# A change to a kernel

A Trainium2 kernel in raw Bass. Each change is traced through the code before it is run; then its result is given, and at the end why.

## The inputs

From the reference program:

~~~python
D_MODEL = 1024
BATCH = 1
SEQ = 1024
DEPTH = 1
DEC_BATCH = 8
DEC_SEQ = 16
PAST_LEN = 512
CHUNK = 64
MIX_W = D_MODEL // 2
N_BRANCH = 4
CONV_W = 4
EPS = 1e-6
S5_GROUP = 16
S5_GROUPS = MIX_W // S5_GROUP
S5_STATE = 64
GDN_HEADS = 4
GDN_DK = MIX_W // GDN_HEADS
GDN_DV = MIX_W // GDN_HEADS
LRU_BLOCKS = 8
LRU_BW = MIX_W // LRU_BLOCKS
LRU_C = 8.0
SSD_HEADS = 8
SSD_HEADDIM = MIX_W // SSD_HEADS
SSD_GROUPS = 2
SSD_STATE = 128
SSD_CONV_DIM = MIX_W + 2 * SSD_GROUPS * SSD_STATE
N_EXPERTS = 16
N_EXPERT_GROUPS = 4
EXPERTS_PER_GROUP = N_EXPERTS // N_EXPERT_GROUPS
TOP_K = 2
D_EXPERT = D_MODEL // 2
MOE_BLOCK = 128
IN_SPLITS = (MIX_W, 3 * MIX_W, MIX_W, GDN_HEADS, GDN_HEADS, MIX_W, MIX_W, MIX_W, SSD_CONV_DIM, SSD_HEADS, N_BRANCH * D_MODEL)
IN_COLS = sum(IN_SPLITS)
kernel_name = 'hybrid_streaming_encoder_step'
~~~

## The kernel

This version passes the check below. Parts that the changes do not touch are left out, as marked.

~~~python
from contextlib import ExitStack
import numpy as np
import concourse.bass as bass
from concourse import mybir
F32 = mybir.dt.float32
ALU = mybir.AluOpType
ACT = mybir.ActivationFunctionType
AX = mybir.AxisListType
P = 128
D = 1024
KD = D // P
NP_TOK, NSEQ, SLEN = 1024, 8, 16
T = NP_TOK + NSEQ * SLEN
N3 = T // 3
NT = T // P
MIX = D // 2
KM = MIX // P
GH, SH = 4, 8
NE = 16
EPS = 1e-6
CW = 3 + NP_TOK + NSEQ * (3 + SLEN)
TWO_PI_HI = 6.28125
TWO_PI_LO = float(2 * np.pi - 6.28125)
ROUND = 12582912.0
CST = {}
def _cst(name, n):
    CST[name] = (sum(v[1] for v in CST.values()), n)
_cst("ident", P); _cst("ones", P); _cst("level", 7 * P)
_cst("neg_prompt", P); _cst("neg_sample", P); _cst("last", P); _cst("row", NSEQ); _cst("eps", 1); _cst("tri", 16)
NCST = sum(v[1] for v in CST.values())
VEC = {}
def _vec(name, n):
    VEC[name] = (sum(v[1] for v in VEC.values()), n)
# ... lines 34 to 38 left out
NVEC = sum(v[1] for v in VEC.values())
def plan_tiles():
# ... lines 41 to 45 left out
    def merge(k):
        return [x for m in range(KD) for x in (("gate%d" % k, m, 0), ("br%d" % k, m, 1))]
# ... lines 48 to 58 left out
    names += merge(0)
    names += [("out", m, m % 2) for m in range(KD)]
    names += [("ss_moe", 0, 0)]
    for e in range(NE):
        names += [x for m in range(4) for x in (("hg%d" % e, m, 0), ("hu%d" % e, m, 1))]
        names += [("down%d" % e, m, m % 2) for m in range(KD)]
    names += [("ss_final", 0, 0)]
    count, at = [0, 0], {}
    for name, m, s in names:
        at[(name, m)] = (s, count[s])
        count[s] += 1
    return at
FILL = plan_tiles()
def plan_loads():
    loads = [("ada", g, g % 2) for g in range(12)]
    def add(*names):
        for a, g in names:
            loads.append((a, g, (len(loads)) % 2))
    add(("qkv", 0), ("qkv", 1), ("qkv", 2), ("zb", 0), ("gdn_state", 0))
    def merge(k):
        add(("gate%d" % k, 0), ("br%d" % k, 0), ("gate%d" % k, 1))
# ... lines 80 to 84 left out
    add(("ua", 0), ("s5_bc", 0), ("glu", 0))
    merge(0)
    add(("out", 0), ("out", 1))
    for e in range(NE):
        loads += [("hg%d" % e, 0, 0), ("hu%d" % e, 0, 1), ("down%d" % e, 0, 2)]
    return loads
LOADS = plan_loads()
SLOT = {(a, g): s for a, g, s in LOADS}
# ... lines 93 to 99 left out
def last_reader(a, g):
    if a in ("ada", "gdn_state", "ssd_state", "lru_w", "s5_bc"):
        return None
    if a.startswith("down") or a.startswith("br"):
        return (a, KD - 1)
    if a == "glu":
        return (a, 3)
    return (a, 4 * g + 3)
def build(nc, A):
    with ExitStack() as ctx:
        def sb(name, shape):
            return ctx.enter_context(nc.sbuf_tensor(name, shape, F32))
        def sem(name):
            return ctx.enter_context(nc.semaphore(name))
# ... lines 114 to 117 left out
        cond = sb("cond", [P, 72])
        rows = sb("rows", [P, T])
        hist = sb("hist", [P, 24 * 24])
        hist_out = sb("hist_out", [P, 24 * 27])
        s5c = sb("s5c", [P, 16 * 36])
        s5x = sb("s5x", [P, 2 * 16 * 8])
        s5_out = sb("s5_out", [P, 2 * 16 * 9])
        lru_out = sb("lru_out", [P, 4 * 9])
        lruc = sb("lruc", [P, 32])
        wrows = sb("wrows", [P, KD * 16])
        wrouter = sb("wrouter", [P, KD * 16])
        small = sb("small", [P, 512])
        ARENA = 46080
        arena = sb("arena", [P, ARENA])
        psum = ctx.enter_context(nc.psum_tensor("psum", [P, 8 * 512], F32))
        def cut(start, n):
            assert start + n <= ARENA
            return arena[:, start:start + n]
        W = [cut(0, 4096), cut(4096, 4096), cut(31232, 4096)]
        HT = cut(8192, KD * T).rearrange("p (k t) -> p k t", k=KD)
        Y = cut(17408, KM * T).rearrange("p (k t) -> p k t", k=KM)
        R0 = 22016
        MRG0 = 36864
        merged = cut(MRG0, KD * T).rearrange("p (k t) -> p k t", k=KD)
        X = cut(R0, KD * T).rearrange("p (k t) -> p k t", k=KD)
        def bank(b, n=512, w=1):
            return psum[:, 512 * b:512 * b + n]
        def pset(s):
            return psum[:, 1536 * s:1536 * (s + 1)].rearrange("p (b c) -> p b c", b=3)[:, :, 0:N3]
        def tri3(ap):
            return ap.rearrange("p (b c) -> p b c", b=3)
        def c_(name, a=0, n=None):
            o, w = CST[name]
            return cst[:, o + a:o + a + (w if n is None else n)]
        def v_(name, a=0, n=1):
            return vec[:, VEC[name][0] + a:VEC[name][0] + a + n]
        ident, ones = c_("ident"), c_("ones")
        mod3 = mod[:, :].rearrange("p (m s) -> p m s", s=9)
        amul3 = amul[:, :].rearrange("p (w m s) -> p w m s", w=2, s=9)
        def seqs(ap):
            return ap[:, NP_TOK:T].rearrange("p (b t) -> p b t", t=SLEN)
        s_const = sem("s_const"); s_x = sem("s_x"); s_xr = sem("s_xr")
        s_w = [sem("s_w%d" % i) for i in range(3)]
        s_fill = [sem("s_fillA"), sem("s_fillB")]
        s_free = [sem("s_freeA"), sem("s_freeB")]
        s_dve = sem("s_dve"); s_act = sem("s_act")
        s_phase = sem("s_phase")
# ... lines 165 to 178 left out
        a_mag = sem("a_mag"); a_th = sem("a_th"); a_sin = sem("a_sin"); a_bs = sem("a_bs"); a_bt = sem("a_bt")
        a_btc = sem("a_btc"); a_u = sem("a_u"); a_x = sem("a_x"); a_y = sem("a_y"); a_ys = sem("a_ys")
        a_yd = sem("a_yd"); a_g = sem("a_g"); a_gs = sem("a_gs")
        m_r = sem("m_r"); m_sc = sem("m_sc"); m_gate = sem("m_gate"); m_gt = sem("m_gt"); m_gtc = sem("m_gtc")
        m_gb = sem("m_gb"); m_gbc = sem("m_gbc"); m_sg = sem("m_sg"); m_hid = sem("m_hid")
        class Steps:
            def __init__(self, eng, own):
                self.eng, self.own, self.n = eng, own, {}
# ... lines 187 to 189 left out
            def then(self, ins, s=None):
                s = self.own if s is None else s
                self.tell(ins, s)
                self.eng.wait_ge(s, self.n[s.name])
        def end_phase(eng, n):
            eng.drain().then_inc(s_phase, 1)
            eng.wait_ge(s_phase, 3 * (n + 1))
        def wait_fill(eng, name, m):
            s, k = FILL[(name, m)]
            eng.wait_ge(s_fill[s], k + 1)
            return s
        def freed(eng, name, m):
            s, k = FILL[(name, m)]
            eng.wait_ge(s_free[s], k + 1)
        def wait_load(eng, a, g):
            s = SLOT[(a, g)]
            eng.wait_ge(s_w[s], 16 * slot_count(a, g))
            return W[s]
        block = ctx.enter_context(nc.Block())
        tmp0 = 35840
        QKV = cut(R0, 12 * T).rearrange("p (m t) -> p m t", m=12)
# ... lines 211 to 218 left out
        XBC = cut(R0, 8 * T).rearrange("p (m t) -> p m t", m=8)
# ... lines 220 to 226 left out
        XF = cut(R0, 4 * T).rearrange("p (m t) -> p m t", m=4)
        cb_l = [cut(Rl, CW), cut(Rl + CW + 1, CW)]
        lt = [cut(Rl + 2400 + i * T, T) for i in range(6)]
        U = XF
        sCOS, sSIN = cut(Rl, T), cut(Rl + T, T)
        st = [cut(Rl + (2 + i) * T, T) for i in range(6)]
        sBT = cut(Rl + 8 * T, 1024)
        sMASK = rows[:, :]
        hid = cut(35328, KM * T).rearrange("p (k t) -> p k t", k=KM)
        E0 = 35328 + 4 * T
        sq_e = [cut(E0, T), cut(E0 + T, T)]
        rs_e, rt_e = cut(E0 + 2 * T, T), cut(E0 + 3 * T, T)
        sg = sq_e
        gbc = [rs_e, rt_e]
        gateT = cut(E0 + 4 * T, T)
        G0 = 35328
        res_tmp = cut(E0 + 5 * T, P)
        cmpA, cmpB = cut(E0, 576), cut(E0 + 576, 576)
        scores, rsel, rank, top, rw, gates = [cut(G0 + 144 * i, 144) for i in range(6)]
        grp = cut(G0 + 144 * 6, 36 * 4)
        mg_sig = [cut(R0, T), cut(R0 + T, T)]
        mg_tmp = cut(R0 + 2 * T, T)
        colG, colE, colB = small[:, 0:80], small[:, 96:112], small[:, 112:116]
# ... lines 250 to 255 left out
        def hd(ap, h):
            return ap.rearrange("p (h t) -> p h t", h=h)
        def over(ap, n):
            return ap.unsqueeze(2).to_broadcast([ap.shape[0], ap.shape[1], n])
# ... lines 260 to 276 left out
        def pe_tile(pe, name, m, w, src, K):
            s, k = FILL[(name, m)]
            if k >= 1:
                pe.wait_ge(s_free[s], k)
            for n in range(3):
                for kk in range(K):
                    last = nc.tensor.matmul(pset(s)[:, n, :], w[:, kk, :], src[:, kk, n * N3:(n + 1) * N3],
                                            start=(kk == 0), stop=(kk == K - 1))
            last.then_inc(s_fill[s], 1)
# ... lines 286 to 300 left out
        def act_sumsq(act, name, m, sq, srcs):
            for q, src in zip(sq_no[(name, m)], srcs):
                if q >= 2:
                    act.wait_ge(*sq_reader[q - 2])
                nc.scalar.activation(sq[q % 2], src, ACT.Square).then_inc(s_sq, 1)
        def act_root(St, name, m, dst, scale):
            s = wait_fill(St.eng, name, m)
            if root_no[(name, m)] >= 1:
                St.eng.wait_ge(s_recip, root_no[(name, m)])
            nc.scalar.activation(tri3(dst), pset(s), ACT.Sqrt, bias=c_("eps"), scale=scale).then_inc(s_free[s], 1)
        def dve_recip(V, name, m, rs, rt):
            freed(V.eng, name, m)
            V.then(nc.vector.reciprocal(rs, rt), s_recip)
# ... lines 314 to 340 left out
        def dve_conv(V, n, c, dst, wname, wt, ntile, bias=None):
# ... lines 342 to 360 left out
        MERGES = [1, 3, 2, 0]
# ... lines 362 to 389 left out
        def dve_residual(V, name, m, gate, tmp):
# ... lines 391 to 399 left out
            nc.vector.tensor_tensor(t, ps[:, 2, NP_TOK - 2 * N3:N3].rearrange("p (b t) -> p b t", t=SLEN),
                                    over(g[:, 1:9], SLEN), ALU.mult).then_inc(s_free[s], 1)
            freed(V.eng, name, m)
            V.then(nc.vector.tensor_tensor(seqs(x), seqs(x), t, ALU.add))
        LEV = [7] * 8 + [4]
        LEV0 = [7 * c for c in range(9)]
        NC7 = NT - 1
        @block.sync
        def _(sp):
            for dst, name in ((cst, "cst"), (vec, "vec"), (cond, "cT"), (hist, "hist"), (wrows, "wrows"), (wrouter, "wrouter")):
                sp.dma_start(dst[:, :], A[name]).then_inc(s_const, 16)
            sp.dma_start(X, A["xT"]).then_inc(s_x, 16)
            before = {}
            for a, g, s in LOADS:
                if s == 2 and s not in before:
                    sp.wait_ge(s_phase, 3 * 14)
                if s in before:
                    pa, pg = before[s]
                    if pa == "ada":
                        sp.wait_ge(s_ada, pg + 1)
                    elif pa == "gdn_state":
                        sp.wait_ge(c_ss, NC7)
                        sp.dma_start(A["gdn_p"], cS).then_inc(s_pstate, 16)
                        sp.wait_ge(c_ss, NC7 + GH)
# ... lines 424 to 435 left out
                    else:
                        f, k = FILL[last_reader(pa, pg)]
                        sp.wait_ge(s_fill[f], k + 1)
                sp.dma_start(W[s], A[a][g]).then_inc(s_w[s], 16)
                before[s] = (a, g)
                if a == "out" and g == 1:
                    sp.wait_ge(s_phase, 3 * 14)
                    sp.dma_start(X, A["xT"]).then_inc(s_xr, 16)
            sp.wait_ge(s_phase, 3 * 18)
            sp.dma_start(A["yT"], HT).then_inc(s_out, 16)
            for name, t in (("hist_out", hist_out), ("s5_out", s5_out), ("lru_out", lru_out)):
                sp.dma_start(A[name], t[:, :]).then_inc(s_out, 16)
            sp.wait_ge(s_out, 16 * 4)
        @block.tensor
        def _(pe):
# ... lines 451 to 673 left out
            wr = wrouter[:, :].rearrange("p (k c) -> p k c", k=KD)
            for c in range(NT):
                for k in range(KD):
                    last = nc.tensor.matmul(bank(6)[:, 16 * c:16 * c + 16], HT[:, k, c * P:(c + 1) * P], wr[:, k, :],
                                            start=(k == 0), stop=(k == KD - 1))
            last.then_inc(m_r, 1)
            pe.wait_ge(m_gate, 1)
            for c in range(NT):
                last = nc.tensor.transpose(psum[0:16, P * c:P * (c + 1)], gates[:, 16 * c:16 * c + 16], ident)
            last.then_inc(m_gt, 1)
            end_phase(pe, 15)
            for e in range(NE):
                wg = wait_load(pe, "hg%d" % e, 0).rearrange("p (m k c) -> p m k c", m=4, k=KD)
                wu = wait_load(pe, "hu%d" % e, 0).rearrange("p (m k c) -> p m k c", m=4, k=KD)
                for n in range(3):
                    b = 3 * e + n
                    if b >= 2:
                        pe.wait_ge(m_gbc, b - 1)
                    nc.tensor.matmul(bank(6 + b % 2)[:, 0:N3], ident[0:16, e:e + 1].to_broadcast([16, P]),
                                     gateT[0:16, n * N3:(n + 1) * N3], start=True, stop=True).then_inc(m_gb, 1)
                for m in range(4):
                    pe_tile(pe, "hg%d" % e, m, wg[:, m], HT, KD)
                    pe_tile(pe, "hu%d" % e, m, wu[:, m], HT, KD)
                pe.wait_ge(m_hid, 4 * (e + 1))
                wd = wait_load(pe, "down%d" % e, 0).rearrange("p (m k c) -> p m k c", m=8, k=KM)
                for m in range(KD):
                    pe_tile(pe, "down%d" % e, m, wd[:, m], hid, KM)
            end_phase(pe, 16)
            pe_sumsq(pe, "ss_final", 0, sq_e)
            end_phase(pe, 17)
        @block.scalar
        def _(act):
            S = Steps(act, s_act)
            act.wait_ge(s_const, 16 * 6)
            act.wait_ge(s_x, 16)
            S.then(nc.scalar.activation(cond[:, :], cond[:, :], ACT.Silu), s_cond)
# ... lines 710 to 828 left out
            act_sumsq(act, "ss_moe", 0, sq_e, [X[:, k, :] for k in range(KD)])
            act_root(S, "ss_moe", 0, rt_e, 1.0 / D)
            act.wait_ge(m_r, 1)
            nc.scalar.activation(scores, bank(6)[:, 0:144], ACT.Sigmoid).then_inc(m_sc, 1)
            end_phase(act, 15)
            for e in range(NE):
                for n in range(3):
                    b = 3 * e + n
                    act.wait_ge(m_gb, b + 1)
                    if e >= 2:
                        act.wait_ge(m_hid, 4 * (e - 1))
                    nc.scalar.activation(gbc[e % 2][:, n * N3:(n + 1) * N3], bank(6 + b % 2)[:, 0:N3],
                                         ACT.Copy).then_inc(m_gbc, 1)
                for m in range(4):
                    s = wait_fill(act, "hg%d" % e, m)
                    if 4 * e + m >= 2:
                        act.wait_ge(m_hid, 4 * e + m - 1)
                    nc.scalar.activation(tri3(sg[m % 2]), pset(s), ACT.Silu).then_inc(s_free[s], 1)
            end_phase(act, 16)
            act_sumsq(act, "ss_final", 0, sq_e, [X[:, k, :] for k in range(KD)])
            act_root(S, "ss_final", 0, rt_e, 1.0 / D)
            end_phase(act, 17)
        @block.vector
        def _(dve):
            V = Steps(dve, s_dve)
            tt, ts, stt = nc.vector.tensor_tensor, nc.vector.tensor_scalar, nc.vector.scalar_tensor_tensor
            dve.wait_ge(s_const, 16 * 6)
            dve.wait_ge(s_ada, 12)
            V.then(tt(mod3, bank(6)[:, 0:432].rearrange("p (m s) -> p m s", s=9), over(v_("b_ada", 0, 48), 9), ALU.add))
# ... lines 858 to 1144 left out
            end_phase(dve, 13)
            dve.wait_ge(s_xr, 16)
            for m in range(KD):
                dve_residual(V, "out", m, 16, hid[:, 0, :])
            end_phase(dve, 14)
            dve_recip(V, "ss_moe", 0, rs_e, rt_e)
            V.rs = rs_e
            dve_norm(V, X, HT, amul3[:, 1], mod3[:, 24:32, :])
            dve.wait_ge(m_sc, 1)
            V.then(tt(hd(rsel, 9), hd(scores, 9), by(v_("rbias", 0, NE), 9), ALU.add))
            def ranks(dst, src, n):
                s4 = src.rearrange("p (n j) -> p n j", j=4)
                si, sj = s4.unsqueeze(2).to_broadcast([P, n, 4, 4]), s4.unsqueeze(3).to_broadcast([P, n, 4, 4])
# ... lines 1158 to 1163 left out
                V.then(tt(cmpA[:, 0:16 * n], cmpA[:, 0:16 * n], cmpB[:, 0:16 * n], ALU.add))
                V.then(nc.vector.reduce_sum(dst.rearrange("p (n j) -> p n j", j=4), ca, axis=AX.X))
            ranks(rank, rsel, 36)
            V.then(ts(top, rank, 1.5, None, ALU.is_lt))
            V.then(tt(rw, top, rsel, ALU.mult))
            V.then(nc.vector.reduce_sum(grp[:, 0:36], rw.rearrange("p (n j) -> p n j", j=4), axis=AX.X))
            ranks(grp[:, 36:72], grp[:, 0:36], 9)
            V.then(ts(grp[:, 36:72], grp[:, 36:72], 0.5, None, ALU.is_lt))
            V.then(tt(rw, scores, top, ALU.mult))
            V.then(tt(hd(rw, 36), hd(rw, 36), over(grp[:, 36:72], 4), ALU.mult))
            V.then(nc.vector.reduce_sum(grp[:, 72:81], hd(rw, 9), axis=AX.X))
            V.then(nc.vector.reciprocal(grp[:, 72:81], grp[:, 72:81]))
            V.then(tt(hd(gates, 9), hd(rw, 9), over(grp[:, 72:81], NE), ALU.mult), m_gate)
            dve.wait_ge(m_gt, 1)
            V.then(nc.vector.tensor_copy(gateT[0:16, :], psum[0:16, 0:T]), m_gtc)
            end_phase(dve, 15)
            for e in range(NE):
                dve.wait_ge(m_gbc, 3 * (e + 1))
                for m in range(4):
                    freed(dve, "hg%d" % e, m)
                    s = wait_fill(dve, "hu%d" % e, m)
                    tt(tri3(hid[:, m, :]), tri3(sg[m % 2]), pset(s), ALU.mult).then_inc(s_free[s], 1)
                    freed(dve, "hu%d" % e, m)
                    V.then(tt(hid[:, m, :], hid[:, m, :], gbc[e % 2], ALU.mult), m_hid)
                for m in range(KD):
                    dve_residual(V, "down%d" % e, m, 40, res_tmp)
            end_phase(dve, 16)
            dve_recip(V, "ss_final", 0, rs_e, rt_e)
            for k in range(KD):
                V.then(stt(out=HT[:, k, :], in0=X[:, k, :], scalar=v_("norm_final", k), in1=rs_e, op0=ALU.mult, op1=ALU.mult))
            end_phase(dve, 17)
def _outs():
    return {"yT": (P, KD, T), "hist_out": (P, 24 * 27), "s5_out": (P, 288), "lru_out": (P, 36),
            "gdn_p": (P, 512), "gdn_s": (P, 4096), "ssd_p": (P, 512), "ssd_s": (P, 4096)}
def _constants():
    c = np.zeros((P, NCST), np.float32)
    def put(name, a):
        o, w = CST[name]
        c[:, o:o + w] = a
# ... lines 1203 to 1209 left out
    put("last", np.broadcast_to(t % SLEN == SLEN - 1, (P, P)))
    put("row", s // SLEN == np.arange(NSEQ)[None, :])
    put("eps", EPS)
    j, i = np.arange(16) // 4, np.arange(16) % 4
    put("tri", np.broadcast_to(i < j, (P, 16)))
    return c
def _pack(w):
    k, m = w.shape[0] // P, w.shape[1] // P
    per = 32 // k
    a = w.reshape(k, P, m, P).transpose(2, 1, 0, 3).reshape(m // per, per, P, k, P)
    return np.ascontiguousarray(a.transpose(0, 2, 1, 3, 4)).reshape(m // per, P, 4096)
def kernel(**inputs):
# ... lines 1222 to 1232 left out
    arr = {"cst": _constants()}
# ... lines 1234 to 1238 left out
    def put(name, a):
        o, w = VEC[name]
        vec[:a.shape[0], o:o + w] = a
    for n, src in (("norm_mix", "norm_mix_w"), ("norm_moe", "norm_moe_w"), ("b_ada", "b_ada"), ("s5_d", "s5_d"),
                   ("gdn_norm", "gdn_norm_w"), ("lru_conv_b", "lru_conv_b"), ("lru_b_a", "lru_b_a"),
                   ("lru_b_x", "lru_b_x"), ("lru_lambda", "lru_lambda"), ("ssd_conv_b", "ssd_conv_b"),
                   ("ssd_norm", "ssd_norm_w"), ("s5_re", "s5_a_re"), ("s5_im", "s5_a_im")):
        put(n, cols(i[src][0].reshape(-1)))
    put("norm_final", cols(i["norm_final_w"]))
    for n, src in (("gdn_conv", "gdn_conv_w"), ("lru_conv", "lru_conv_w"), ("ssd_conv", "ssd_conv_w")):
# ... lines 1249 to 1256 left out
    for n, src in (("s5_x0r", "state_s5_re"), ("s5_x0i", "state_s5_im")):
# ... lines 1258 to 1264 left out
        arr[n] = _pack(w[:, o[n]:o[n] + width])
# ... lines 1266 to 1272 left out
    arr["out"] = _pack(i["w_out"][0])
    g = i["s5_w_glu"][0].reshape(4, P, 4, P).transpose(1, 2, 0, 3).reshape(P, 2048)
    arr["glu"] = padded(g)
    for e in range(NE):
        arr["hg%d" % e] = _pack(i["moe_w_gate"][0, e])
        arr["hu%d" % e] = _pack(i["moe_w_up"][0, e])
        arr["down%d" % e] = _pack(i["moe_w_down"][0, e])
    arr["gdn_state"] = np.ascontiguousarray(i["state_gdn"][0].transpose(2, 0, 1, 3)).reshape(1, P, 4096)
    arr["ssd_state"] = np.ascontiguousarray(i["state_ssd"][0].transpose(3, 0, 1, 2)).reshape(1, P, 4096)
    lw = np.zeros((P, 2, 4, P), f)
# ... lines 1283 to 1296 left out
    arrays, aps = {}, {}
    for name, a in arr.items():
        a = np.ascontiguousarray(a)
        arrays["in_" + name] = a
        aps[name] = nc.dram_tensor("in_" + name, a.shape, F32, kind="ExternalInput").ap()
    for name, shape in _outs().items():
        aps[name] = nc.dram_tensor("out_" + name, shape, F32, kind="ExternalOutput").ap()
    build(nc, aps)
    r = _run(nc, [arrays], core_ids=[0]).results[0]
    o = {name: np.asarray(r["out_" + name]) for name in _outs()}
    y = o["yT"].transpose(1, 0, 2).reshape(D, T).T
# ... lines 1308 to 1318 left out
    return tuple(np.ascontiguousarray(x) for x in got)
~~~

## The check

Each version is built for the chip and then run in the instruction-level simulator with its race detector on. The run must end, and the outputs must be finite and agree with the reference within bounds. A version can fail by a data race, a semaphore race, a deadlock, NaN or inf, wrong values, a read of memory that it has not written, or a refusal by the build. The simulator fills memory that was never written with NaN and refuses most reads of bytes that still belong to an earlier tile.

## Change 1, to the kernel above

~~~diff
--- before.py
+++ after.py
@@ -17,6 +17,8 @@
 KM = MIX // P
 GH, SH = 4, 8
 NE = 16
+BLK = 128
+NB = -(-(2 * T + NE * (BLK - 1)) // BLK)
 EPS = 1e-6
 CW = 3 + NP_TOK + NSEQ * (3 + SLEN)
 TWO_PI_HI = 6.28125
@@ -27,6 +29,7 @@
     CST[name] = (sum(v[1] for v in CST.values()), n)
 _cst("ident", P); _cst("ones", P); _cst("level", 7 * P)
 _cst("neg_prompt", P); _cst("neg_sample", P); _cst("last", P); _cst("row", NSEQ); _cst("eps", 1); _cst("tri", 16)
+_cst("token", NT); _cst("block", NB); _cst("before", NE)
 NCST = sum(v[1] for v in CST.values())
 VEC = {}
 def _vec(name, n):
@@ -59,9 +62,6 @@
     names += merge(0)
     names += [("out", m, m % 2) for m in range(KD)]
     names += [("ss_moe", 0, 0)]
-    for e in range(NE):
-        names += [x for m in range(4) for x in (("hg%d" % e, m, 0), ("hu%d" % e, m, 1))]
-        names += [("down%d" % e, m, m % 2) for m in range(KD)]
     names += [("ss_final", 0, 0)]
     count, at = [0, 0], {}
     for name, m, s in names:
@@ -85,8 +85,6 @@
     add(("ua", 0), ("s5_bc", 0), ("glu", 0))
     merge(0)
     add(("out", 0), ("out", 1))
-    for e in range(NE):
-        loads += [("hg%d" % e, 0, 0), ("hu%d" % e, 0, 1), ("down%d" % e, 0, 2)]
     return loads
 LOADS = plan_loads()
 SLOT = {(a, g): s for a, g, s in LOADS}
@@ -100,7 +98,7 @@
 def last_reader(a, g):
     if a in ("ada", "gdn_state", "ssd_state", "lru_w", "s5_bc"):
         return None
-    if a.startswith("down") or a.startswith("br"):
+    if a.startswith("br"):
         return (a, KD - 1)
     if a == "glu":
         return (a, 3)
@@ -119,21 +117,21 @@
         rows = sb("rows", [P, T])
         hist = sb("hist", [P, 24 * 24])
         hist_out = sb("hist_out", [P, 24 * 27])
-        s5c = sb("s5c", [P, 16 * 36])
+        s5c = sb("s5c", [P, 16 * 34])
         s5x = sb("s5x", [P, 2 * 16 * 8])
         s5_out = sb("s5_out", [P, 2 * 16 * 9])
         lru_out = sb("lru_out", [P, 4 * 9])
         lruc = sb("lruc", [P, 32])
         wrows = sb("wrows", [P, KD * 16])
         wrouter = sb("wrouter", [P, KD * 16])
-        small = sb("small", [P, 512])
+        small = sb("small", [P, 400])
         ARENA = 46080
         arena = sb("arena", [P, ARENA])
         psum = ctx.enter_context(nc.psum_tensor("psum", [P, 8 * 512], F32))
         def cut(start, n):
             assert start + n <= ARENA
             return arena[:, start:start + n]
-        W = [cut(0, 4096), cut(4096, 4096), cut(31232, 4096)]
+        W = [cut(0, 4096), cut(4096, 4096)]
         HT = cut(8192, KD * T).rearrange("p (k t) -> p k t", k=KD)
         Y = cut(17408, KM * T).rearrange("p (k t) -> p k t", k=KM)
         R0 = 22016
@@ -157,7 +155,7 @@
         def seqs(ap):
             return ap[:, NP_TOK:T].rearrange("p (b t) -> p b t", t=SLEN)
         s_const = sem("s_const"); s_x = sem("s_x"); s_xr = sem("s_xr")
-        s_w = [sem("s_w%d" % i) for i in range(3)]
+        s_w = [sem("s_w%d" % i) for i in range(2)]
         s_fill = [sem("s_fillA"), sem("s_fillB")]
         s_free = [sem("s_freeA"), sem("s_freeB")]
         s_dve = sem("s_dve"); s_act = sem("s_act")
@@ -179,8 +177,15 @@
         a_mag = sem("a_mag"); a_th = sem("a_th"); a_sin = sem("a_sin"); a_bs = sem("a_bs"); a_bt = sem("a_bt")
         a_btc = sem("a_btc"); a_u = sem("a_u"); a_x = sem("a_x"); a_y = sem("a_y"); a_ys = sem("a_ys")
         a_yd = sem("a_yd"); a_g = sem("a_g"); a_gs = sem("a_gs")
-        m_r = sem("m_r"); m_sc = sem("m_sc"); m_gate = sem("m_gate"); m_gt = sem("m_gt"); m_gtc = sem("m_gtc")
-        m_gb = sem("m_gb"); m_gbc = sem("m_gbc"); m_sg = sem("m_sg"); m_hid = sem("m_hid")
+        m_r = sem("m_r"); m_sc = sem("m_sc"); m_mask = sem("m_mask"); m_maskt = sem("m_maskt"); m_nblk = sem("m_nblk")
+        m_start = sem("m_start"); m_pos = sem("m_pos"); m_post = sem("m_post"); m_posi = sem("m_posi"); m_tab = sem("m_tab")
+        m_ht = sem("m_ht"); m_htok = sem("m_htok"); m_hst = sem("m_hst"); m_zero = sem("m_zero"); m_idz = sem("m_idz")
+        m_scat = sem("m_scat"); m_idl = sem("m_idl"); m_idt = sem("m_idt"); m_idx = sem("m_idx")
+        e_w = [sem("e_w%d" % i) for i in range(2)]; e_x = [sem("e_x%d" % i) for i in range(2)]
+        e_xt = sem("e_xt"); e_xc = sem("e_xc"); e_g = sem("e_g"); e_u = sem("e_u"); e_sg = sem("e_sg"); e_hid = sem("e_hid")
+        e_ht = sem("e_ht"); e_htc = sem("e_htc"); e_d = sem("e_d"); e_ya = sem("e_ya"); e_yd = sem("e_yd")
+        e_st = [sem("e_st%d" % i) for i in range(2)]
+        f_y = [sem("f_y%d" % i) for i in range(2)]; f_f = sem("f_f"); f_t = sem("f_t"); f_x = sem("f_x")
         class Steps:
             def __init__(self, eng, own):
                 self.eng, self.own, self.n = eng, own, {}
@@ -232,18 +237,38 @@
         st = [cut(Rl + (2 + i) * T, T) for i in range(6)]
         sBT = cut(Rl + 8 * T, 1024)
         sMASK = rows[:, :]
-        hid = cut(35328, KM * T).rearrange("p (k t) -> p k t", k=KM)
-        E0 = 35328 + 4 * T
+        E0 = 35328
         sq_e = [cut(E0, T), cut(E0 + T, T)]
         rs_e, rt_e = cut(E0 + 2 * T, T), cut(E0 + 3 * T, T)
-        sg = sq_e
-        gbc = [rs_e, rt_e]
-        gateT = cut(E0 + 4 * T, T)
-        G0 = 35328
-        res_tmp = cut(E0 + 5 * T, P)
-        cmpA, cmpB = cut(E0, 576), cut(E0 + 576, 576)
-        scores, rsel, rank, top, rw, gates = [cut(G0 + 144 * i, 144) for i in range(6)]
-        grp = cut(G0 + 144 * 6, 36 * 4)
+        res_tmp = cut(E0 + 4 * T, P)
+        G0 = E0 + 4 * T + P
+        scores, rsel, rank, picked, weight, first1, rtmp = [cut(G0 + 144 * i, 144) for i in range(7)]
+        grp = cut(G0 + 144 * 7, 36 * 4)
+        btab = cut(G0 + 144 * 8, NB * NB)
+        cmpA, cmpB = cut(31232, 576), cut(31232 + 576, 576)
+        ones_row, mask_row, cum_row = cut(E0, T), cut(E0 + 2 * T, T), cut(E0 + 3 * T, T)
+        htok = [cut(17408, D), cut(18432, D)]
+        INT = mybir.dt.int32
+        w12 = hist[:, 0:18].rearrange("p (k c) -> p k c", k=2)
+        posf, posi = hist[:, 20:38], hist[:, 40:58].bitcast(INT)
+        idxi = hist[:, 60:60 + NB].bitcast(INT)
+        ecol = hist[0:16, 100:110]
+        erow = hist[0:1, 120:120 + 8 * NB].rearrange("p (a j) -> p a j", j=NB)
+        eint_at = hist[0:1, 540:540 + NB].bitcast(INT).rearrange("p (a j) -> p a j", j=NB)
+        eint = hist[0:1, 400:400 + 4 * NB].bitcast(INT).rearrange("p (a j) -> p a j", j=NB)
+        islot = cut(G0 + 144 * 8 + NB * NB, BLK)
+        WSET = 31232
+        wset = cut(0, 12288)
+        xg = [cut(12288, D), cut(13312, D)]
+        xT = [cut(14336, D), cut(15360, D)]
+        esg, ehid, ehT = cut(16384, 512), cut(16896, 512), cut(17408, 512)
+        yb = [cut(17920, D), cut(18944, D)]
+        yg = [[cut(12288 + 1024 * (2 * i + k), D) for k in range(2)] for i in range(2)]
+        ff = [cut(16384, D), cut(17408, D)]
+        ftmp = cut(18432, D)
+        h_rows = A["h_rows"]
+        y_rows = A["y_rows"]
+        slot_token = A["slot_token"]
         mg_sig = [cut(R0, T), cut(R0 + T, T)]
         mg_tmp = cut(R0 + 2 * T, T)
         colG, colE, colB = small[:, 0:80], small[:, 96:112], small[:, 112:116]
@@ -404,6 +429,10 @@
         LEV = [7] * 8 + [4]
         LEV0 = [7 * c for c in range(9)]
         NC7 = NT - 1
+        def store_block(sp, j):
+            sp.wait_ge(e_ya, j + 1)
+            sp.wait_ge(e_yd, j + 1)
+            sp.dma_start(y_rows[j * BLK:(j + 1) * BLK, :], yb[j % 2]).then_inc(e_st[j % 2], 16)
         @block.sync
         def _(sp):
             for dst, name in ((cst, "cst"), (vec, "vec"), (cond, "cT"), (hist, "hist"), (wrows, "wrows"), (wrouter, "wrouter")):
@@ -411,8 +440,6 @@
             sp.dma_start(X, A["xT"]).then_inc(s_x, 16)
             before = {}
             for a, g, s in LOADS:
-                if s == 2 and s not in before:
-                    sp.wait_ge(s_phase, 3 * 14)
                 if s in before:
                     pa, pg = before[s]
                     if pa == "ada":
@@ -441,7 +468,28 @@
                 if a == "out" and g == 1:
                     sp.wait_ge(s_phase, 3 * 14)
                     sp.dma_start(X, A["xT"]).then_inc(s_xr, 16)
-            sp.wait_ge(s_phase, 3 * 18)
+            sp.wait_ge(m_zero, 1)
+            sp.dma_start(slot_token.rearrange("(p j) o -> p (j o)", p=P), cmpB[:, 0:NB]).then_inc(m_idz, 16)
+            for c in range(NT):
+                sp.wait_ge(m_htok, c + 1)
+                sp.dma_start(h_rows[c * P:(c + 1) * P, :], htok[c % 2]).then_inc(m_hst, 16)
+            sp.wait_ge(m_scat, 16 * 18)
+            sp.dma_start(islot[0:NB, :], slot_token.rearrange("(j p) o -> j (p o)", p=BLK)).then_inc(m_idl, 16)
+            sp.wait_ge(s_phase, 3 * 16)
+            e0 = sp.value_load(eint[:, 0, 0:1], min_val=0, max_val=NE - 1)
+            sp.dma_start(wset, A["moe"][bass.ds(e0, 1)].rearrange("a p c -> (a p) c")).then_inc(e_w[1], 16)
+            for j in range(NB):
+                nxt = sp.value_load(eint[:, 1, j:j + 1], min_val=0, max_val=NE - 1)
+                new = sp.value_load(eint[:, 2, j:j + 1], min_val=0, max_val=1)
+                other = sp.value_load(eint[:, 3, j:j + 1], min_val=0, max_val=WSET)
+                if j:
+                    sp.wait_ge(e_d, j)
+                sp.dma_start(arena[:, bass.ds(other, 12288)], A["moe"][bass.ds(nxt, 1)].rearrange("a p c -> (a p) c"),
+                             cond=(new > 0)).then_inc(e_w[j % 2], 16)
+                if j:
+                    store_block(sp, j - 1)
+            store_block(sp, NB - 1)
+            sp.wait_ge(s_phase, 3 * 19)
             sp.dma_start(A["yT"], HT).then_inc(s_out, 16)
             for name, t in (("hist_out", hist_out), ("s5_out", s5_out), ("lru_out", lru_out)):
                 sp.dma_start(A[name], t[:, :]).then_inc(s_out, 16)
@@ -674,33 +722,82 @@
             wr = wrouter[:, :].rearrange("p (k c) -> p k c", k=KD)
             for c in range(NT):
                 for k in range(KD):
-                    last = nc.tensor.matmul(bank(6)[:, 16 * c:16 * c + 16], HT[:, k, c * P:(c + 1) * P], wr[:, k, :],
+                    last = nc.tensor.matmul(bank(7)[:, 16 * c:16 * c + 16], HT[:, k, c * P:(c + 1) * P], wr[:, k, :],
                                             start=(k == 0), stop=(k == KD - 1))
             last.then_inc(m_r, 1)
-            pe.wait_ge(m_gate, 1)
             for c in range(NT):
-                last = nc.tensor.transpose(psum[0:16, P * c:P * (c + 1)], gates[:, 16 * c:16 * c + 16], ident)
-            last.then_inc(m_gt, 1)
+                if c >= 2:
+                    pe.wait_ge(m_htok, c - 1)
+                for k in range(KD):
+                    last = nc.tensor.transpose(bank(2 * (c % 2) + k // 4)[:, P * (k % 4):P * (k % 4 + 1)],
+                                               HT[:, k, c * P:(c + 1) * P], ident)
+                last.then_inc(m_ht, 1)
+            pe.wait_ge(m_mask, 1)
+            for c in range(NT):
+                last = nc.tensor.transpose(psum[0:16, 2048 + P * c:2048 + P * (c + 1)], picked[:, 16 * c:16 * c + 16], ident)
+            last.then_inc(m_maskt, 1)
+            pe.wait_ge(m_nblk, 1)
+            nc.tensor.matmul(bank(7)[0:16, 200:201], c_("before")[0:16], ecol[:, 1:2], start=True, stop=True).then_inc(m_start, 1)
+            pe.wait_ge(m_pos, 1)
+            for c in range(NT):
+                nc.tensor.transpose(bank(7)[:, 16 * c:16 * c + 16], cum_row[0:16, c * P:(c + 1) * P], ident[0:16, 0:16])
+            nc.tensor.matmul(bank(7)[0:1, 256:256 + NB], ones[0:16, 0:1], cmpB[0:16, 0:NB],
+                             start=True, stop=True).then_inc(m_post, 1)
+            pe.wait_ge(m_idl, 16)
+            nc.tensor.transpose(bank(4)[:, 0:NB], islot[0:NB, :], ident[0:NB, 0:NB]).then_inc(m_idt, 1)
             end_phase(pe, 15)
-            for e in range(NE):
-                wg = wait_load(pe, "hg%d" % e, 0).rearrange("p (m k c) -> p m k c", m=4, k=KD)
-                wu = wait_load(pe, "hu%d" % e, 0).rearrange("p (m k c) -> p m k c", m=4, k=KD)
-                for n in range(3):
-                    b = 3 * e + n
-                    if b >= 2:
-                        pe.wait_ge(m_gbc, b - 1)
-                    nc.tensor.matmul(bank(6 + b % 2)[:, 0:N3], ident[0:16, e:e + 1].to_broadcast([16, P]),
-                                     gateT[0:16, n * N3:(n + 1) * N3], start=True, stop=True).then_inc(m_gb, 1)
-                for m in range(4):
-                    pe_tile(pe, "hg%d" % e, m, wg[:, m], HT, KD)
-                    pe_tile(pe, "hu%d" % e, m, wu[:, m], HT, KD)
-                pe.wait_ge(m_hid, 4 * (e + 1))
-                wd = wait_load(pe, "down%d" % e, 0).rearrange("p (m k c) -> p m k c", m=8, k=KM)
-                for m in range(KD):
-                    pe_tile(pe, "down%d" % e, m, wd[:, m], hid, KM)
+            def turn_block(j):
+                pe.wait_ge(e_x[j % 2], 16 * (j // 2 + 1))
+                if j:
+                    pe.wait_ge(e_xc, j)
+                for k in range(KD):
+                    last = nc.tensor.transpose(bank(2 + k // 4)[:, P * (k % 4):P * (k % 4 + 1)],
+                                               xg[j % 2][:, k * P:(k + 1) * P], ident)
+                last.then_inc(e_xt, 1)
+            turn_block(0)
+            for j in range(NB):
+                at = pe.value_load(eint_at[:, 0, j:j + 1], min_val=0, max_val=WSET)
+                pe.wait_ge(e_w[(j + 1) % 2], 16 * ((j + 1) // 2 + (1 if j % 2 == 0 else 0)))
+                if j >= 1:
+                    pass
+                pe.wait_ge(e_xc, j + 1)
+                x = xT[j % 2]
+                if j:
+                    pe.wait_ge(e_hid, j)
+                for w, s in ((0, e_g), (1, e_u)):
+                    for k in range(KD):
+                        last = nc.tensor.matmul(bank(w), x[:, k * P:(k + 1) * P],
+                                                arena[:, bass.ds(at + (4096 * w + 512 * k), 512)],
+                                                start=(k == 0), stop=(k == KD - 1))
+                    last.then_inc(s, 1)
+                if j + 1 < NB:
+                    turn_block(j + 1)
+                pe.wait_ge(e_hid, j + 1)
+                for k in range(4):
+                    last = nc.tensor.transpose(bank(4)[:, k * P:(k + 1) * P], ehid[:, k * P:(k + 1) * P], ident)
+                last.then_inc(e_ht, 1)
+                pe.wait_ge(e_htc, j + 1)
+                if j:
+                    pe.wait_ge(e_ya, j)
+                    pe.wait_ge(e_yd, j)
+                for n in range(2):
+                    for k in range(4):
+                        last = nc.tensor.matmul(bank(6 + n), ehT[:, k * P:(k + 1) * P],
+                                                arena[:, bass.ds(at + (8192 + 1024 * k + 512 * n), 512)],
+                                                start=(k == 0), stop=(k == 3))
+                last.then_inc(e_d, 1)
             end_phase(pe, 16)
+            for c in range(NT):
+                pe.wait_ge(f_f, c + 1)
+                if c >= 2:
+                    pe.wait_ge(f_x, c - 1)
+                for k in range(KD):
+                    last = nc.tensor.transpose(bank(2 * (c % 2) + k // 4)[:, P * (k % 4):P * (k % 4 + 1)],
+                                               ff[c % 2][:, k * P:(k + 1) * P], ident)
+                last.then_inc(f_t, 1)
+            end_phase(pe, 17)
             pe_sumsq(pe, "ss_final", 0, sq_e)
-            end_phase(pe, 17)
+            end_phase(pe, 18)
         @block.scalar
         def _(act):
             S = Steps(act, s_act)
@@ -829,25 +926,62 @@
             act_sumsq(act, "ss_moe", 0, sq_e, [X[:, k, :] for k in range(KD)])
             act_root(S, "ss_moe", 0, rt_e, 1.0 / D)
             act.wait_ge(m_r, 1)
-            nc.scalar.activation(scores, bank(6)[:, 0:144], ACT.Sigmoid).then_inc(m_sc, 1)
+            nc.scalar.activation(scores, bank(7)[:, 0:144], ACT.Sigmoid).then_inc(m_sc, 1)
+            for c in range(NT):
+                act.wait_ge(m_ht, c + 1)
+                if c >= 2:
+                    act.wait_ge(m_hst, 16 * (c - 1))
+                nc.scalar.activation(htok[c % 2], psum[:, 1024 * (c % 2):1024 * (c % 2 + 1)], ACT.Copy).then_inc(m_htok, 1)
+            act.wait_ge(m_hst, 16 * NT)
             end_phase(act, 15)
-            for e in range(NE):
-                for n in range(3):
-                    b = 3 * e + n
-                    act.wait_ge(m_gb, b + 1)
-                    if e >= 2:
-                        act.wait_ge(m_hid, 4 * (e - 1))
-                    nc.scalar.activation(gbc[e % 2][:, n * N3:(n + 1) * N3], bank(6 + b % 2)[:, 0:N3],
-                                         ACT.Copy).then_inc(m_gbc, 1)
-                for m in range(4):
-                    s = wait_fill(act, "hg%d" % e, m)
-                    if 4 * e + m >= 2:
-                        act.wait_ge(m_hid, 4 * e + m - 1)
-                    nc.scalar.activation(tri3(sg[m % 2]), pset(s), ACT.Silu).then_inc(s_free[s], 1)
+            def act_turned(j):
+                act.wait_ge(e_xt, j + 1)
+                if j >= 2:
+                    act.wait_ge(e_u, j - 1)
+                nc.scalar.activation(xT[j % 2], psum[:, 1024:2048], ACT.Copy).then_inc(e_xc, 1)
+            act_turned(0)
+            for j in range(NB):
+                act.wait_ge(e_g, j + 1)
+                if j:
+                    act.wait_ge(e_hid, j)
+                nc.scalar.activation(esg, bank(0), ACT.Silu).then_inc(e_sg, 1)
+                if j + 1 < NB:
+                    act_turned(j + 1)
+                act.wait_ge(e_d, j + 1)
+                if j >= 2:
+                    act.wait_ge(e_st[j % 2], 16 * (j // 2))
+                nc.scalar.activation(yb[j % 2][:, 0:512], bank(6), ACT.Copy).then_inc(e_ya, 1)
+            for i in range(2):
+                act.wait_ge(e_st[i], 16 * (NB // 2))
             end_phase(act, 16)
+            end_phase(act, 17)
             act_sumsq(act, "ss_final", 0, sq_e, [X[:, k, :] for k in range(KD)])
             act_root(S, "ss_final", 0, rt_e, 1.0 / D)
-            end_phase(act, 17)
+            end_phase(act, 18)
+        @block.gpsimd
+        def _(pool):
+            pool.wait_ge(s_const, 16 * 6)
+            pool.wait_ge(m_idz, 16)
+            pool.wait_ge(m_posi, 1)
+            for k in range(2):
+                for c in range(NT):
+                    pool.indirect_dma_start(out=slot_token, out_offset=bass.IndirectOffsetOnAxis(
+                        ap=posi[:, NT * k + c:NT * k + c + 1], axis=0),
+                        in_=c_("token", c, 1), in_offset=None).then_inc(m_scat, 16)
+            pool.wait_ge(s_phase, 3 * 16)
+            for j in range(NB):
+                if j >= 2:
+                    pool.wait_ge(e_xt, j - 1)
+                pool.indirect_dma_start(out=xg[j % 2], out_offset=None, in_=h_rows, in_offset=bass.IndirectOffsetOnAxis(
+                    ap=idxi[:, j:j + 1], axis=0)).then_inc(e_x[j % 2], 16)
+            pool.wait_ge(s_phase, 3 * 17)
+            for c in range(NT):
+                if c >= 2:
+                    pool.wait_ge(f_f, c - 1)
+                for k in range(2):
+                    pool.indirect_dma_start(out=yg[c % 2][k], out_offset=None, in_=y_rows,
+                                            in_offset=bass.IndirectOffsetOnAxis(
+                                                ap=posi[:, NT * k + c:NT * k + c + 1], axis=0)).then_inc(f_y[c % 2], 16)
         @block.vector
         def _(dve):
             V = Steps(dve, s_dve)
@@ -1145,11 +1279,14 @@
             end_phase(dve, 13)
             dve.wait_ge(s_xr, 16)
             for m in range(KD):
-                dve_residual(V, "out", m, 16, hid[:, 0, :])
+                dve_residual(V, "out", m, 16, res_tmp)
             end_phase(dve, 14)
             dve_recip(V, "ss_moe", 0, rs_e, rt_e)
             V.rs = rs_e
             dve_norm(V, X, HT, amul3[:, 1], mod3[:, 24:32, :])
+            V.then(nc.vector.memset(cmpB[:, 0:NB], 0.0), m_zero)
+            V.then(nc.vector.memset(ones_row[0:16], 1.0))
+            dve.wait_ge(m_idz, 16)
             dve.wait_ge(m_sc, 1)
             V.then(tt(hd(rsel, 9), hd(scores, 9), by(v_("rbias", 0, NE), 9), ALU.add))
             def ranks(dst, src, n):
@@ -1164,34 +1301,98 @@
                 V.then(tt(cmpA[:, 0:16 * n], cmpA[:, 0:16 * n], cmpB[:, 0:16 * n], ALU.add))
                 V.then(nc.vector.reduce_sum(dst.rearrange("p (n j) -> p n j", j=4), ca, axis=AX.X))
             ranks(rank, rsel, 36)
-            V.then(ts(top, rank, 1.5, None, ALU.is_lt))
-            V.then(tt(rw, top, rsel, ALU.mult))
-            V.then(nc.vector.reduce_sum(grp[:, 0:36], rw.rearrange("p (n j) -> p n j", j=4), axis=AX.X))
+            V.then(ts(picked, rank, 1.5, None, ALU.is_lt))
+            V.then(tt(rtmp, picked, rsel, ALU.mult))
+            V.then(nc.vector.reduce_sum(grp[:, 0:36], hd(rtmp, 36), axis=AX.X))
             ranks(grp[:, 36:72], grp[:, 0:36], 9)
             V.then(ts(grp[:, 36:72], grp[:, 36:72], 0.5, None, ALU.is_lt))
-            V.then(tt(rw, scores, top, ALU.mult))
-            V.then(tt(hd(rw, 36), hd(rw, 36), over(grp[:, 36:72], 4), ALU.mult))
-            V.then(nc.vector.reduce_sum(grp[:, 72:81], hd(rw, 9), axis=AX.X))
+            V.then(tt(hd(picked, 36), hd(picked, 36), over(grp[:, 36:72], 4), ALU.mult), m_mask)
+            V.then(ts(first1, rank, 0.5, None, ALU.is_lt))
+            V.then(tt(first1, first1, picked, ALU.mult))
+            V.then(tt(weight, scores, picked, ALU.mult))
+            V.then(nc.vector.reduce_sum(grp[:, 72:81], hd(weight, 9), axis=AX.X))
             V.then(nc.vector.reciprocal(grp[:, 72:81], grp[:, 72:81]))
-            V.then(tt(hd(gates, 9), hd(rw, 9), over(grp[:, 72:81], NE), ALU.mult), m_gate)
-            dve.wait_ge(m_gt, 1)
-            V.then(nc.vector.tensor_copy(gateT[0:16, :], psum[0:16, 0:T]), m_gtc)
+            V.then(tt(hd(weight, 9), hd(weight, 9), over(grp[:, 72:81], NE), ALU.mult))
+            def pick_both(dst, src):
+                V.then(tt(rtmp, src, first1, ALU.mult))
+                V.then(nc.vector.reduce_sum(dst[:, 0, :], hd(rtmp, 9), axis=AX.X))
+                V.then(tt(rsel, src, picked, ALU.mult))
+                V.then(tt(rsel, rsel, rtmp, ALU.subtract))
+                V.then(nc.vector.reduce_sum(dst[:, 1, :], hd(rsel, 9), axis=AX.X))
+            pick_both(w12, weight)
+            dve.wait_ge(m_maskt, 1)
+            V.then(nc.vector.tensor_copy(mask_row[0:16], psum[0:16, 2048:2048 + T]))
+            V.then(nc.vector.tensor_tensor_scan(cum_row[0:16], ones_row[0:16], mask_row[0:16], 0.0, ALU.mult, ALU.add))
+            V.then(ts(ecol[:, 0:1], cum_row[0:16, T - 1:T], 1.0 / BLK, (BLK - 1.0) / BLK - 0.498, ALU.mult, ALU.add))
+            V.then(ts(ecol[:, 0:1], ecol[:, 0:1], ROUND, None, ALU.add))
+            V.then(ts(ecol[:, 1:2], ecol[:, 0:1], ROUND, None, ALU.subtract), m_nblk)
+            dve.wait_ge(m_start, 1)
+            V.then(tt(ecol[:, 2:3], bank(7)[0:16, 200:201], ecol[:, 1:2], ALU.add))
+            V.then(ts(ecol[:, 3:4], bank(7)[0:16, 200:201], float(BLK), -1.0, ALU.mult, ALU.add))
+            V.then(ts(cum_row[0:16], cum_row[0:16], ecol[:, 3:4], None, ALU.add))
+            V.then(ts(cmpB[0:16, 0:NB], c_("block")[0:16], ecol[:, 2:3], None, ALU.is_ge), m_pos)
+            dve.wait_ge(m_post, 1)
+            V.then(nc.vector.tensor_copy(cmpA[:, 0:144], bank(7)[:, 0:144]))
+            V.then(ts(erow[:, 0, :], bank(7)[0:1, 256:256 + NB], NE - 1.0, None, ALU.min))
+            pick_both(posf.rearrange("p (k c) -> p k c", k=2), cmpA[:, 0:144])
+            V.then(nc.vector.tensor_copy(posi, posf), m_posi)
+            ei, ej = erow[:, 0, :], erow[:, 0, :]
+            big = btab[0:1].rearrange("p (j i) -> p j i", i=NB)
+            V.then(tt(big, ei.unsqueeze(1).to_broadcast([1, NB, NB]), ej.unsqueeze(2).to_broadcast([1, NB, NB]), ALU.is_le))
+            V.then(stt(out=big, in0=big, scalar=100.0, in1=ei.unsqueeze(1).to_broadcast([1, NB, NB]),
+                       op0=ALU.mult, op1=ALU.add))
+            V.then(nc.vector.tensor_reduce(erow[:, 1, :], big, AX.X, ALU.min))
+            V.then(ts(erow[:, 1, :], erow[:, 1, :], NE - 1.0, None, ALU.min))
+            V.then(nc.vector.memset(erow[:, 2, :], 1.0))
+            V.then(tt(erow[:, 2, 1:NB], erow[:, 0, 1:NB], erow[:, 0, 0:NB - 1], ALU.not_equal))
+            V.then(nc.vector.memset(erow[:, 4, :], 1.0))
+            V.then(nc.vector.tensor_tensor_scan(erow[:, 3, :], erow[:, 4, :], erow[:, 2, :], 0.0, ALU.mult, ALU.add))
+            V.then(ts(erow[:, 4, :], erow[:, 3, :], 0.5, -0.25, ALU.mult, ALU.add))
+            V.then(ts(erow[:, 4, :], erow[:, 4, :], ROUND, None, ALU.add))
+            V.then(ts(erow[:, 4, :], erow[:, 4, :], ROUND, None, ALU.subtract))
+            V.then(stt(out=erow[:, 4, :], in0=erow[:, 4, :], scalar=-2.0, in1=erow[:, 3, :], op0=ALU.mult, op1=ALU.add))
+            V.then(ts(erow[:, 3, :], erow[:, 4, :], float(WSET), None, ALU.mult))
+            V.then(ts(erow[:, 5, :], erow[:, 3, :], -1.0, float(WSET), ALU.mult, ALU.add))
+            V.then(nc.vector.tensor_copy(eint, erow[:, 0:4, :]))
+            V.then(nc.vector.tensor_copy(eint_at[:, 0, :], erow[:, 5, :]), m_tab)
+            dve.wait_ge(m_idt, 1)
+            V.then(nc.vector.tensor_copy(idxi, bank(4)[:, 0:NB]), m_idx)
             end_phase(dve, 15)
-            for e in range(NE):
-                dve.wait_ge(m_gbc, 3 * (e + 1))
-                for m in range(4):
-                    freed(dve, "hg%d" % e, m)
-                    s = wait_fill(dve, "hu%d" % e, m)
-                    tt(tri3(hid[:, m, :]), tri3(sg[m % 2]), pset(s), ALU.mult).then_inc(s_free[s], 1)
-                    freed(dve, "hu%d" % e, m)
-                    V.then(tt(hid[:, m, :], hid[:, m, :], gbc[e % 2], ALU.mult), m_hid)
-                for m in range(KD):
-                    dve_residual(V, "down%d" % e, m, 40, res_tmp)
+            for j in range(NB):
+                dve.wait_ge(e_sg, j + 1)
+                dve.wait_ge(e_u, j + 1)
+                if j:
+                    dve.wait_ge(e_ht, j)
+                tt(ehid, esg, bank(1), ALU.mult).then_inc(e_hid, 1)
+                dve.wait_ge(e_ht, j + 1)
+                nc.vector.tensor_copy(ehT, bank(4)).then_inc(e_htc, 1)
+                dve.wait_ge(e_d, j + 1)
+                if j >= 2:
+                    dve.wait_ge(e_st[j % 2], 16 * (j // 2))
+                nc.vector.tensor_copy(yb[j % 2][:, 512:1024], bank(7)).then_inc(e_yd, 1)
             end_phase(dve, 16)
+            for c in range(NT):
+                for k in range(2):
+                    dve.wait_ge(f_y[c % 2], 32 * (c // 2 + 1))
+                if c >= 2:
+                    dve.wait_ge(f_t, c - 1)
+                V.then(ts(ff[c % 2], yg[c % 2][0], w12[:, 0, c:c + 1], None, ALU.mult))
+                V.then(stt(out=ff[c % 2], in0=yg[c % 2][1], scalar=w12[:, 1, c:c + 1], in1=ff[c % 2],
+                           op0=ALU.mult, op1=ALU.add), f_f)
+                dve.wait_ge(f_t, c + 1)
+                p8 = psum[:, 1024 * (c % 2):1024 * (c % 2 + 1)]
+                xc = X[:, :, c * P:(c + 1) * P]
+                if c < NT - 1:
+                    V.then(tt(hd(ftmp, 8), hd(p8, 8), over(mod3[:, 40:48, 0], P), ALU.mult))
+                else:
+                    V.then(tt(ftmp.rearrange("p (k b t) -> p k b t", k=8, b=8), p8.rearrange("p (k b t) -> p k b t", k=8, b=8),
+                              mod3[:, 40:48, 1:9].unsqueeze(3).to_broadcast([P, 8, 8, SLEN]), ALU.mult))
+                V.then(tt(xc, xc, hd(ftmp, 8), ALU.add), f_x)
+            end_phase(dve, 17)
             dve_recip(V, "ss_final", 0, rs_e, rt_e)
             for k in range(KD):
                 V.then(stt(out=HT[:, k, :], in0=X[:, k, :], scalar=v_("norm_final", k), in1=rs_e, op0=ALU.mult, op1=ALU.mult))
-            end_phase(dve, 17)
+            end_phase(dve, 18)
 def _outs():
     return {"yT": (P, KD, T), "hist_out": (P, 24 * 27), "s5_out": (P, 288), "lru_out": (P, 36),
             "gdn_p": (P, 512), "gdn_s": (P, 4096), "ssd_p": (P, 512), "ssd_s": (P, 4096)}
@@ -1210,6 +1411,9 @@
     put("last", np.broadcast_to(t % SLEN == SLEN - 1, (P, P)))
     put("row", s // SLEN == np.arange(NSEQ)[None, :])
     put("eps", EPS)
+    put("token", s + P * np.arange(NT)[None, :])
+    put("block", np.broadcast_to(np.arange(NB), (P, NB)))
+    put("before", s < np.arange(NE)[None, :])
     j, i = np.arange(16) // 4, np.arange(16) % 4
     put("tri", np.broadcast_to(i < j, (P, 16)))
     return c
@@ -1273,10 +1477,8 @@
     arr["out"] = _pack(i["w_out"][0])
     g = i["s5_w_glu"][0].reshape(4, P, 4, P).transpose(1, 2, 0, 3).reshape(P, 2048)
     arr["glu"] = padded(g)
-    for e in range(NE):
-        arr["hg%d" % e] = _pack(i["moe_w_gate"][0, e])
-        arr["hu%d" % e] = _pack(i["moe_w_up"][0, e])
-        arr["down%d" % e] = _pack(i["moe_w_down"][0, e])
+    arr["moe"] = np.concatenate([i[n][0].reshape(NE, -1, P, wd).transpose(0, 2, 1, 3).reshape(NE, P, 4096)
+                                 for n, wd in (("moe_w_gate", 512), ("moe_w_up", 512), ("moe_w_down", 1024))], axis=2)
     arr["gdn_state"] = np.ascontiguousarray(i["state_gdn"][0].transpose(2, 0, 1, 3)).reshape(1, P, 4096)
     arr["ssd_state"] = np.ascontiguousarray(i["state_ssd"][0].transpose(3, 0, 1, 2)).reshape(1, P, 4096)
     lw = np.zeros((P, 2, 4, P), f)
@@ -1301,6 +1503,8 @@
         aps[name] = nc.dram_tensor("in_" + name, a.shape, F32, kind="ExternalInput").ap()
     for name, shape in _outs().items():
         aps[name] = nc.dram_tensor("out_" + name, shape, F32, kind="ExternalOutput").ap()
+    for name, shape in (("h_rows", (T, D)), ("y_rows", (NB * BLK, D)), ("slot_token", (NB * BLK, 1))):
+        aps[name] = nc.dram_tensor(name, shape, F32, kind="Internal").ap()
     build(nc, aps)
     r = _run(nc, [arrays], core_ids=[0]).results[0]
     o = {name: np.asarray(r["out_" + name]) for name in _outs()}
~~~

### Trace

1. Hunks in order.
- Constants: BLK=128, NB=ceil((2304+2032)/128)=34. `cst` gains 9+34+16=59 columns.
- The expert entries leave `FILL` and `LOADS`, and `W` keeps two slots.
- `s5c` shrinks by 32 columns and `small` by 112.
- Semaphores m_* (except m_r and m_sc, which were there before), e_* and f_* are new.
- Layout: `hid` goes, E0 moves to 35328, and `res_tmp` is now `cut(E0 + 4 * T, P)`. Routing scratch, `hist` views and block buffers are new.
- sync: stores of `h_rows`, zeroing of `slot_token`, weight loads with `cond`, block stores.
- tensor: router output moves to bank 7; transposes, block matmuls and an added phase.
- scalar, gpsimd, vector: matching parts. In the vector part `dve_residual(V, "out", m, 16, res_tmp)` replaces `hid[:, 0, :]`.
- Host: `moe` packed, three internal DRAM tensors.

2. Space. `cst` grows 59 columns, and 32+112=144 go, so SBUF use falls. Whether hidden lines read `s5c` past 544 or `small` past 400 is left out. The `hist` views end at 574 of 576. The scratch ends at islot: G0=39936+128=40064, btab at 41216, islot 42372 to 42500, under 46080.

3. Weight slots. The initial load increments `e_w[1]`, and load j increments `e_w[j%2]`. The tensor engine's waits: j=0 wants e_w[1]>=16 (initial); j=1 wants e_w[0]>=16 (load 0); j=2 wants e_w[1]>=32 (initial and load 1); j=33 wants e_w[0]>=16*17=272 (loads 0,2,...,32, seventeen). The counts agree if a skipped conditional DMA still increments, which the printed code does not show. Can two loads on one semaphore be in flight? Load j+2 is issued after `sp.wait_ge(e_d, j + 2)`, which follows block j+1, whose wait covered load j. That wait closes it.

4. Which set is overwritten? erow[3] at j=0: the scan gives 1, 0.25 rounds to 0, so parity is 1, `other`=31232 and `at`=0. The first block of an expert loads the next one into the opposite set after e_d>=j, when the former owner has finished. The second set ends at 43520, and X (22016 to 31232) is untouched. Closed.

5. Block buffers. `xg` is refilled at j>=2 after e_xt>=j-1, so block j-2's transposes are done. `xT` is rewritten after e_u>=j-1, also block j-2. `yb` uses e_st by parity; at j=2 it waits for 16, which is store 0. At the end 17 stores per parity meet 16*17. These hold.

6. Routing PSUM. Router results sit in bank 7 columns 0:144, read by the scalar engine before m_sc. The tensor engine's next bank-7 write waits m_nblk, reached after the vector engine passed m_sc. Token transposes use banks 0 to 3, mask transposes columns 2048 to 3200, which are banks 4 to 6. No two of these engines share a bank unordered here.

7. `h_rows` stores. The scalar engine makes htok 0 and 1 freely, and sync issues stores 0 and 1 after m_htok 1 and 2, both `.then_inc(m_hst, 16)`. At c=2 the scalar engine runs `act.wait_ge(m_hst, 16 * (c - 1))`, i.e. 16, before rewriting htok[0]. Is store 0 certain to be complete? Sync never waits for store 0 before store 1. The Trainium skill's page on DMA says a DMA's sixteen increments come from engines that finish independently, and that two DMAs in flight on one semaphore can fill each other's count. So 16 may come partly from store 1: a real fault in phase 15. Anything in an earlier phase would come first.

8. Phase 14: `res_tmp` and its neighbours. E0 + 4*T = 35328 + 4608 = 39936, so `res_tmp` is 39936 to 40064. `merged = cut(MRG0, KD * T)` covers 36864 to 46080. The new buffer lies inside it: offset 3072 = 2*1152 + 768, i.e. k=2, tokens 768 to 896. The old temporary, `hid[:, 0, :]`, was 35328 to 36480 and ended below 36864.

9. Is `merged` still live during the residual? The `out` product has KD=8 contraction tiles and the plan places it directly after merge(0); the tensor engine's call is left out, but `merged` is the [8, T] mix buffer standing at that point, and X is reloaded over R0 only then. Tiles go ("out", m, m%2), eight over two fill slots. In `pe_tile`, tile 2 has k>=1 on its slot and waits `s_free`, given by `dve_residual` of tile 0.

10. Trip m=0. `dve_residual` writes `t` (8*16=128 sample values, the size that `res_tmp` holds) with `tt` into the temporary, and that very instruction does `.then_inc(s_free[s], 1)`. Meanwhile the tensor engine may be running tile 1, whose n=2 matmuls read `src[:, 2, 768:1152]`. Does a line order the two? The vector engine has waited only for the fill of tile 0, and the tensor engine waits for no residual before tile 1. So the write of `res_tmp` and the read of `merged` are unordered. Tile 2, m=2, must follow tile 0's write and then reads residual values in place of `merged[:, 2, 768:896]`, so results would be wrong too. Middle and last trips repeat it up to m=7, where no later tile remains.

11. Could the phase wait before the residual close it? `end_phase(dve, 13)` and s_xr>=16 come before m=0. They could only close it if all eight tiles had been multiplied earlier, but with two PSUM slots tiles 2 to 7 need the frees issued inside this loop. So it stays open.

12. Remaining places, briefly. `f_y[c%2]` waits 32 per pair and the next pair is gated by f_f, so it holds. `cmpB` is zeroed, stored, and `dve.wait_ge(m_idz, 16)` stands before `ranks` rewrites it. `slot_token` scatters come after m_idz, and the load after all 18, a total count.

13. Weighing. The overlap of `res_tmp` with `merged` is met in phase 14 on every schedule, ahead of the shared m_hst count in phase 15. The expected first failure is unordered vector writes and tensor reads of the same SBUF bytes, with wrong values as the consequence and the semaphore fault behind it. The one reservation is that the `out` call itself is not printed.

Verdict before the run: it fails with a data race (chance of passing: 5 in 100).

### Result

The version failed with a data race.

~~~text
RaceCondition: Single-core race (core 0)
READ(arena) without proper synchronization with prior op WRITE(arena) which is DVE instruction #2110, but this READ is only synchronized with DVE instructions through #2107.
Prior Instruction I-19520 : DVE TensorTensor out=[dt.float32@arena_set+39936:[[46080, 128], [1, 128]]] in=[dt.float32@psum_set+1280:[[4096, 128], [1, 128]], dt.float32@mod_set+145:[[432, 128], [1, 8], [0, 16]]] op=AluOpType.mult  update:S[s_freeA]++1
Current Instruction I-6879 :  PE Matmult out=[dt.float32@psum_set+2560:[[4096, 128], [1, 384]]] in=[dt.float32@arena_set+39936:[[46080, 128], [1, 384]], dt.float32@arena_set+5376:[[46080, 128], [1, 128]]] start_tensor_calc=False stop_tensor_calc=False tile_size=(128, 128) tile_position=(0, 0) 
~~~

## Trying a fix

Steps 8 to 10 found this fault: DVE #2110 writes arena+39936, `res_tmp`, which starts 3072 columns into `merged`; the PE Matmult reads 384 columns there while ordered only through DVE #2107. The buffer needs bytes below 36864, as before. Step 7's shared `m_hst` is mended too.

~~~diff
--- before.py
+++ after.py
@@ -180,5 +180,6 @@
         m_r = sem("m_r"); m_sc = sem("m_sc"); m_mask = sem("m_mask"); m_maskt = sem("m_maskt"); m_nblk = sem("m_nblk")
         m_start = sem("m_start"); m_pos = sem("m_pos"); m_post = sem("m_post"); m_posi = sem("m_posi"); m_tab = sem("m_tab")
-        m_ht = sem("m_ht"); m_htok = sem("m_htok"); m_hst = sem("m_hst"); m_zero = sem("m_zero"); m_idz = sem("m_idz")
+        m_ht = sem("m_ht"); m_htok = sem("m_htok"); m_zero = sem("m_zero"); m_idz = sem("m_idz")
+        m_hst = [sem("m_hst%d" % i) for i in range(2)]
         m_scat = sem("m_scat"); m_idl = sem("m_idl"); m_idt = sem("m_idt"); m_idx = sem("m_idx")
         e_w = [sem("e_w%d" % i) for i in range(2)]; e_x = [sem("e_x%d" % i) for i in range(2)]
@@ -241,5 +242,5 @@
         sq_e = [cut(E0, T), cut(E0 + T, T)]
         rs_e, rt_e = cut(E0 + 2 * T, T), cut(E0 + 3 * T, T)
-        res_tmp = cut(E0 + 4 * T, P)
+        res_tmp = cut(E0, P)
         G0 = E0 + 4 * T + P
         scores, rsel, rank, picked, weight, first1, rtmp = [cut(G0 + 144 * i, 144) for i in range(7)]
@@ -473,5 +474,5 @@
             for c in range(NT):
                 sp.wait_ge(m_htok, c + 1)
-                sp.dma_start(h_rows[c * P:(c + 1) * P, :], htok[c % 2]).then_inc(m_hst, 16)
+                sp.dma_start(h_rows[c * P:(c + 1) * P, :], htok[c % 2]).then_inc(m_hst[c % 2], 16)
             sp.wait_ge(m_scat, 16 * 18)
             sp.dma_start(islot[0:NB, :], slot_token.rearrange("(j p) o -> j (p o)", p=BLK)).then_inc(m_idl, 16)
@@ -931,7 +932,8 @@
                 act.wait_ge(m_ht, c + 1)
                 if c >= 2:
-                    act.wait_ge(m_hst, 16 * (c - 1))
+                    act.wait_ge(m_hst[c % 2], 16 * (c // 2))
                 nc.scalar.activation(htok[c % 2], psum[:, 1024 * (c % 2):1024 * (c % 2 + 1)], ACT.Copy).then_inc(m_htok, 1)
-            act.wait_ge(m_hst, 16 * NT)
+            for i in range(2):
+                act.wait_ge(m_hst[i], 16 * ((NT + 1 - i) // 2))
             end_phase(act, 15)
             def act_turned(j):
~~~

`res_tmp` at 35328 to 35456 lies below `merged`, on bytes the old `hid[:, 0, :]` used; `sq_e[0]` shares them, likely only after phase 14. Each parity of `m_hst` has one store in flight, and the final counts are 80 and 64 for nine stores. One semaphore is added. Phases 15 to 18 have not run yet: the scatters into `slot_token` and the conditional loads are the main risks. Chance of passing: 66 in 100.

The patched version passed the check.

The run confirms that with `res_tmp` at 35328, below `merged`, the reported pair is gone and phases 15 to 18 pass; the patched version was not run on a chip. The move cures the overlap and gives up nothing. The `m_hst` hunks were not tested alone, so the run does not prove them. The forecast's "likely only after phase 14" rests on left-out lines.

## Why change 1 failed

The rule comes from the code and the message: a scratch write needs ordering against every read of the same bytes by another engine. Before the change no such order was needed, since `hid[:, 0, :]`, 35328 to 36480, ended below `merged`.

A chip would be harmed (not run): tile 2 waits on tile 0's `s_free`, incremented by the overwriting instruction, so it always multiplies residual values in place of `merged[:, 2, 768:896]`.

The trace in hindsight. Steps 8 to 10 decided it, and they hold. Step 9 rested on the left-out `out` matmul call; the message's read settles that `merged` was still its operand.

Step 7's second fault, the shared `m_hst`, is real by the Trainium skill's page on DMA, though no run shows it alone: store 1's increment is ordered neither after the wait for 16 nor after store 0's increments. The patched version splits the semaphore by parity and waits `16 * (c // 2)`.

Step 3's waits end before load j=33, and that load needs none. The 2304 picks fill at most 33 blocks, and at most 32 when an expert is empty, so blocks 32 and 33 both carry expert 15 in `erow[:, 0, :]`, and `cond=(new > 0)` always skips the load.

Step 3's open point, whether a skipped conditional load increments, is settled for the simulator by the passing run. `e_w[0]` must reach 272 through all seventeen even-numbered loads, and sixteen experts give at most sixteen taken loads in all.

To carry over. When a change re-homes a scratch buffer in a hand-cut arena, compute its byte range against every operand still being read in the phase that uses it, and check that each such read is ordered before the scratch write.
